# A change to a kernel

A Trainium2 kernel in raw Bass. Each change is traced through the code before it is run; then its result is given, and at the end why.

## The inputs

From the reference program:

~~~python
D_MODEL = 1024
BATCH = 1
SEQ = 512
DEPTH = 1
CHUNK = 64
EPS = 1e-6
ROPE_THETA = 10000.0
N_BRANCH = 3
D_BRANCH = 1024
MLSTM_HEADS = 4
MLSTM_HD = 256
D_MLSTM = MLSTM_HEADS * MLSTM_HD
CONV_W = 4
MLSTM_F_BIAS = 3.0
DSA_HEADS = 8
DSA_HD = 128
D_DSA = DSA_HEADS * DSA_HD
IDX_HEADS = 8
IDX_HD = 64
DSA_TOPK = 256
Q_BLOCK = 128
N_MEM = 256
MEM_HEADS = 4
MEM_HD = 256
D_MEM = MEM_HEADS * MEM_HD
SPLITS = (2 * D_MLSTM, D_MLSTM, 2 * MLSTM_HEADS, D_MLSTM, D_MLSTM,
          D_DSA, D_DSA, D_DSA, D_DSA, IDX_HEADS * IDX_HD, IDX_HD, IDX_HEADS,
          D_MEM, D_MEM, N_BRANCH * D_MODEL)
D_IN = (2 * D_MLSTM + D_MLSTM + 2 * MLSTM_HEADS + D_MLSTM + D_MLSTM
        + 4 * D_DSA + IDX_HEADS * IDX_HD + IDX_HD + IDX_HEADS
        + 2 * D_MEM + N_BRANCH * D_MODEL)
kernel_name = 'hybrid_mlstm_dsa_memxattn_block'
_drawn_inputs = setup_inputs
def setup_inputs(seed: int = 0) -> dict:
    key = jax.random.key(seed)
    ks = jax.random.split(key, 18)
    f32 = jnp.float32
    nrm = lambda k, shape, scale: jax.random.normal(k, shape, f32) * scale
    gain = lambda k, shape: 1.0 + 0.02 * jax.random.normal(k, shape, f32)
    x = jax.random.normal(ks[0], (BATCH, SEQ, D_MODEL), f32)
    mem = jax.random.normal(ks[1], (BATCH, N_MEM, D_MODEL), f32)
    offsets = jax.random.randint(ks[2], (BATCH, 1), 0, 1024, dtype=jnp.int32)
    positions = offsets + jnp.arange(SEQ, dtype=jnp.int32)[None, :]
    gate_off = jnp.array([0.0, MLSTM_F_BIAS], f32)[None, :, None]
    return {
        'x': x,
        'mem': mem,
        'positions': positions,
        'norm_g': gain(ks[3], (DEPTH, D_MODEL)),
        'mem_norm_g': gain(ks[4], (DEPTH, D_MODEL)),
        'w_in': nrm(ks[5], (DEPTH, D_MODEL, D_IN), D_MODEL ** -0.5),
        'conv_w': nrm(ks[6], (DEPTH, CONV_W, 2 * D_MLSTM), CONV_W ** -0.5),
        'conv_b': nrm(ks[7], (DEPTH, 2 * D_MLSTM), 0.01),
        'mlstm_gate_b': gate_off + nrm(ks[8], (DEPTH, 2, MLSTM_HEADS), 0.1),
        'mlstm_norm_g': gain(ks[9], (DEPTH, MLSTM_HEADS, MLSTM_HD)),
        'dsa_q_norm_g': gain(ks[10], (DEPTH, DSA_HD)),
        'dsa_k_norm_g': gain(ks[11], (DEPTH, DSA_HD)),
        'mem_q_norm_g': gain(ks[12], (DEPTH, MEM_HD)),
        'mem_k_norm_g': gain(ks[13], (DEPTH, MEM_HD)),
        'w_mem_kv': nrm(ks[14], (DEPTH, D_MODEL, 2 * D_MEM), D_MODEL ** -0.5),
        'w_branch': nrm(ks[15], (DEPTH, N_BRANCH, D_BRANCH, D_MODEL), D_BRANCH ** -0.5),
        'w_out': nrm(ks[16], (DEPTH, D_MODEL, D_MODEL), D_MODEL ** -0.5),
    }
def setup_inputs(seed=0):
    import zlib
    import numpy as np
    out = dict(_drawn_inputs(seed))
    spreads = {}
    factors = {'norm_g': 6.448,
     'mem_norm_g': 8.0,
     'conv_b': 8.0,
     'mlstm_norm_g': 8.0,
     'dsa_q_norm_g': 8.0,
     'dsa_k_norm_g': 8.0,
     'mem_q_norm_g': 8.0,
     'mem_k_norm_g': 8.0}
    for name, (base, spread) in spreads.items():
        noise = np.random.default_rng([zlib.crc32(name.encode()), seed]).standard_normal(out[name].shape)
        drawn = base * np.exp(spread * noise) if base else spread * noise
        out[name] = __import__('jax').numpy.asarray(drawn.astype(out[name].dtype))
    for name, factor in factors.items():
        out[name] = (out[name] * factor).astype(out[name].dtype)
    return out
~~~

## The kernel

This version passes the check below. Parts that the changes do not touch are left out, as marked.

~~~python
from contextlib import ExitStack
import numpy as np
import concourse.bass as bass
from concourse import mybir
F32 = mybir.dt.float32
F32R = mybir.dt.float32r
I32 = mybir.dt.int32
ALU = mybir.AluOpType
ACT = mybir.ActivationFunctionType
AX = mybir.AxisListType.X
P = 128
S = 512
D = 1024
TT = S // P
KT = D // P
KH = KT // 2
MEM = 256
MT = MEM // P
CONV = 4
X_TILES = (1, 2, 3, 0)
# ... lines 21 to 27 stand in the diff
M_HEADS, M_HD = 4, 256
TOPK = 128
EPS = 1e-6
ARENA = 9472
P_BLOCKS = 13
# ... lines 33 to 44 left out
I_COLS = I_HD + I_HEADS + 2 * A_HEADS
# ... lines 46 to 71 left out
KV_PANEL, IDX_PANEL = (0, 1, 2, 4), 3
# ... lines 73 to 82 left out
class Steps:
    def __init__(self, eng, sem):
        self.eng, self.sem, self.n, self.turn, self.base, self.per = eng, sem, 0, None, 0, 0
# ... lines 86 to 94 left out
        self.turn, self.per, self.base, self.entered = turn, per, self.n - first * per, self.n
# ... lines 96 to 99 left out
        self.turn = None
def hybrid_block(nc, x, mem, positions, norm_g, mem_norm_g, w_in, conv_w, conv_b, mlstm_gate_b,
# ... lines 102 to 104 left out
    with ctx:
        def sb(name, shape, dt=F32):
            return ctx.enter_context(nc.sbuf_tensor(name, shape, dt))
        def sem(name):
            return ctx.enter_context(nc.semaphore(name))
# ... lines 110 to 112 left out
        w_hi = sb("w_hi", [P, 2, KH, S], F32R)
        w_lo = sb("w_lo", [P, 2, KH, S], F32R)
        y_hi = sb("y_hi", [P, KT, S], F32R)
        y_lo = sb("y_lo", [P, KT, S], F32R)
        yF = sb("yF", [P, KT * S])
# ... lines 118 to 123 left out
        cols = sb("cols", [P, 92])
        gqk = sb("gqk", [P, 2])
# ... lines 126 to 136 left out
        def rounded(name, at, n):
            return nc.alloc_sbuf_tensor_at(name, [P, n], F32R, offset=at)
        x_in = yF[:, :].rearrange("p (t n) -> p t n", t=TT)
        mem_in = merged[:, 0:MT * D].rearrange("p (t n) -> p t n", t=MT)
        g_row = arena[:, 0:D]
        memg_rows = arena[0:KT, D:D + P]
        memg_col = cols[:, 0:KT]
        x_sc = arena[:, 2 * D:4 * D].rearrange("p (b n) -> p b n", b=2)
        junk = arena[:, 4 * D:5 * D]
        idx2_raw = arena[:, 8 * D - KT * I_COLS:8 * D].rearrange("p (k n) -> p k n", k=KT)
        vec_rows = arena[0:92, 5 * D:5 * D + P]
        gain_rows = arena[:, 7 * D + P:7 * D + 3 * P]
        y_flat = [y[:, :, :].rearrange("p k n -> p (k n)") for y in (y_hi, y_lo)]
# ... lines 150 to 156 stand in the diff
        ang = arena[:, 6 * D:6 * D + 256]
        turns = arena[:, 6 * D + 256:6 * D + 512]
        cosd = arena[:, 6 * D + 512:6 * D + 768].rearrange("p (t n) -> p t n", t=TT)
        sind = arena[:, 6 * D + 768:7 * D].rearrange("p (t n) -> p t n", t=TT)
        invf = arena[:, 7 * D:7 * D + 64]
        pos_i = small[:, 0:4].bitcast(I32)
# ... lines 163 to 222 left out
        scratch = small2[0:1, 48:52]
        banks = [ctx.enter_context(nc.psum_tensor(f"proj{b}", [P, S], F32)) for b in range(4)]
        att = [ctx.enter_context(nc.psum_tensor(f"att{b}", [P, S], F32)) for b in range(4)]
        x_landed = [sem(f"x_landed{t}") for t in range(TT)]
        mem_landed = [sem(f"mem_landed{n}") for n in range(2 * MT)]
        g_landed, memg_landed, memg_turned = sem("g_landed"), sem("memg_landed"), sem("memg_turned")
        memg_copied, mem_hi = sem("memg_copied"), sem("mem_hi")
        half_turned, half_hi, half_lo = sem("half_turned"), sem("half_hi"), sem("half_lo")
        piece_landed = [None if j in LAST_PIECES else sem(f"piece_landed{j}") for j in range(len(PIECES))]
        ident_set = sem("ident_set")
        small_landed, vec_landed, ang_landed = sem("small_landed"), sem("vec_landed"), sem("ang_landed")
        w_landed, idx2_landed = [sem("w_landed0"), sem("w_landed1")], sem("idx2_landed")
        w_hi_done, w_lo_done, w_used = sem("w_hi_done"), sem("w_lo_done"), sem("w_used")
        w_first_hi, w_first_lo = sem("w_first_hi"), sem("w_first_lo")
        idx2_hi_done, idx2_lo_done = sem("idx2_hi_done"), sem("idx2_lo_done")
        proj_done = [sem(f"proj_done{b}") for b in range(4)]
# ... lines 239 to 242 left out
        x_turned, xT_hi, xT_lo = sem("x_turned"), sem("xT_hi"), sem("xT_lo")
        vec_turned, vec_copied = sem("vec_turned"), sem("vec_copied")
        ang_ready, sincos, tabs32, tabs_ready = sem("ang_ready"), sem("sincos"), sem("tabs32"), sem("tabs_ready")
# ... lines 246 to 252 left out
        logits, relued, summed = sem("logits"), sem("relued"), sem("summed")
# ... lines 254 to 275 left out
        a_scale, a_hnd, a_turned, a_y, a_ozd = (sem("a_scale"), sem("a_hnd"), sem("a_turned"), sem("a_y"),
                                                sem("a_ozd"))
        g_merged, ones_set = sem("g_merged"), sem("ones_set")
        ys_hi, ys_lo = sem("ys_hi"), sem("ys_lo")
        x_again, out_sent = sem("x_again"), sem("out_sent")
# ... lines 281 to 286 stand in the diff
            return w[k0 * P:(k0 + KH) * P, bass.ds(c0, n)].rearrange("(k p) n -> p k n", p=P)
        wi, wkv, wo = w_in[0], w_mem_kv[0], w_out[0]
        wb = [w_branch[0, j] for j in range(3)]
        def turns_of(eng, steps, n, per, body):
            body(0, True, False)
# ... lines 292 to 299 left out
        def _(sp):
            def load(p, parts):
                for kh in range(2):
                    sp.wait_ge(w_lo_done, p * 2 + (kh - 1))
                    at = 0
                    for w, c0, n in parts:
                        sp.dma_start(w_raw[:, kh, :, at:at + n], w_cols(w, kh * KH, c0, n)).then_inc(w_landed[kh], 16)
                        at += n
            def load_half(p, w, c0, kh):
                sp.wait_ge(w_lo_done, p * 2 + kh - 1)
                sp.dma_start(w_raw[:, kh], w_cols(w, kh * KH, c0, 512)).then_inc(w_landed[kh], 16)
            def load_x(tiles):
                for t in tiles:
                    sp.dma_start(x_in[:, t], x[0, t * P:(t + 1) * P, :]).then_inc(x_landed[t], 16)
            def load_mem(n):
                m, half = half_tile(n)
                at = slice(half * 512, (half + 1) * 512)
                sp.dma_start(mem_in[:, m, at], mem[0, m * P:(m + 1) * P, at]).then_inc(mem_landed[n], 16)
            def load_piece(j, c0):
                kh, k0, k1 = PIECES[j]
                sp.dma_start(w_raw[:, kh, k0:k1, :], wkv[(kh * KH + k0) * P:(kh * KH + k1) * P, c0:c0 + 512]
                             .rearrange("(k p) n -> p k n", p=P))\
# ... lines 322 to 344 stand in the diff
                sp.dma_start(vec_rows[80:88, :], mlstm_norm_g[0].rearrange("h (b n) -> (h b) n", n=P)).then_inc(vec_landed, 16)
                sp.dma_start(vec_rows[88:90, :], mem_q_norm_g[0].rearrange("(b n) -> b n", n=P)).then_inc(vec_landed, 16)
                sp.dma_start(vec_rows[90:92, :], mem_k_norm_g[0].rearrange("(b n) -> b n", n=P)).then_inc(vec_landed, 16)
                sp.dma_start(gain_rows[:, 0:P], dsa_q_norm_g.partition_broadcast(P)).then_inc(small_landed, 16)
                sp.dma_start(gain_rows[:, P:2 * P], dsa_k_norm_g.partition_broadcast(P)).then_inc(small_landed, 16)
                sp.dma_start(gate_b, mlstm_gate_b[0].rearrange("k h -> h k")).then_inc(small_landed, 16)
            load(IDX_PANEL, [(wi, C_QI, 512)])
            load(KV_PANEL[3], [(wkv, 3 * 512, 512)])
            with sp.Fori(0, M_HEADS) as h:
                load(h + MS[0], [(wi, h * M_HD + C_QM, M_HD), (wi, h * M_HD + C_ZM, M_HD)])
            with sp.Fori(0, B_HEADS) as h:
                load(h * 2 + BS[0], [(wi, h * P + (C_QB + c * D), P) for c in range(3)])
                load(h * 2 + (BS[0] + 1), [(wi, h * P + C_ZB, P), (wi, h * P + (C_GATE + 2 * D), P), (wb[2], h * P, P)])
            with sp.Fori(0, A_HEADS) as h:
# ... lines 359 to 365 left out
            sp.wait_ge(ys_lo, 3 * KT)
            for t in range(TT):
                sp.dma_start(x_in[:, t], x[0, t * P:(t + 1) * P, :]).then_inc(x_again, 16)
            with sp.Fori(0, 2) as c:
                load(c + OUT[0], [(wo, c * 512, 512)])
            for c in range(2):
                for t in range(TT):
                    sp.wait_ge(bank_empty[t], OUT[2][t] + c + 1)
                    sp.dma_start(out[0, t * P:(t + 1) * P, c * 512:(c + 1) * 512],
                                 x_in[:, t, c * 512:(c + 1) * 512]).then_inc(out_sent, 16)
            sp.wait_ge(out_sent, 16 * 2 * TT)
        @block.tensor
        def _(pe):
            mm, turn = nc.tensor.matmul, nc.tensor.transpose
# ... lines 380 to 391 left out
            def panel(p, blocks, hooks=None):
                hooks = hooks or {}
                slot = 0
                for kh in range(2):
                    pe.wait_ge(w_lo_done, p * 2 + (kh + 1))
                    for n, (b, used, lhs, rhs, width, before) in enumerate(blocks):
# ... lines 398 to 406 left out
                        if kh == 1:
                            ins.then_inc(proj_done[b], 1)
                        elif n == len(blocks) - 1:
                            ins.then_inc(w_used, 1)
            def w_as_lhs(c0):
                return lambda kh: [lambda k, k0, w=w: w[:, kh, k, c0:c0 + P] for w in (w_hi, w_lo)]
            def w_as_rhs(n):
                return lambda kh: [lambda k, k0, w=w: w[:, kh, k, 0:n] for w in (w_hi, w_lo)]
            def tokens(pair, t):
                return lambda kh: [lambda k, k0, w=w: w[:, k0 + k, t * P:(t + 1) * P] for w in pair]
            def all_tokens(pair):
                return lambda kh: [lambda k, k0, w=w: w[:, k0 + k, :] for w in pair]
            hT, yT = (hT_hi, hT_lo), (y_hi, y_lo)
            def y_split(times):
                return [(ys_lo, (times - 1) * KT + (kh + 1) * KH) for kh in range(2)]
            def turn_tile(n):
                tile, half = half_tile(n)
                if n < 2 * MT:
                    pe.wait_ge(mem_landed[n], 16)
                else:
                    pe.wait_ge(x_scaled, tile - MT + 1)
                if n in (2, 3):
                    pe.wait_ge(xT_lo, n - 1)
# ... lines 430 to 440 stand in the diff
            def vector_transposes():
                pe.wait_ge(vec_landed, 16 * 5)
                pe.wait_ge(xT_lo, 9)
                turn(att[2][:, 0:92], vec_rows, ident[0:92, 0:92]).then_inc(vec_turned, 1)
            def ki_transposes():
                pe.wait_ge(bank_empty[NARROW_BANK], 2)
                pe.wait_ge(xT_lo, 10)
                for t in range(TT):
                    ins = turn(att[3][:, t * I_COLS:(t + 1) * I_COLS], kiF[:, t * P:(t + 1) * P],
                               ident[0:I_COLS, 0:I_COLS])
                ins.then_inc(ki_turned, 1)
            def gates_to_rows():
                pe.wait_ge(gates_copied, 1)
                pe.wait_ge(xT_lo, 12)
# ... lines 455 to 459 left out
            def k_transposes():
                pe.wait_ge(k_low, 1)
                pe.wait_ge(gates_read, 1)
                pe.wait_ge(vec_copied, 1)
# ... lines 464 to 479 left out
            def logit(u):
# ... lines 481 to 489 left out
                mm(att[u % 3][:, 0:n], q, idxT[6][:, 0:n], start=True, stop=False)
                mm(att[u % 3][:, 0:n], q, idxT[7][:, 0:n], start=False, stop=True).then_inc(logits, 1)
            def some(call, lo, hi):
                return [lambda u=u: call(u) for u in range(lo, hi)]
            memT = (memT_hi, memT_lo)
            def kv_panel(i, hooks, by_piece=(None, None)):
                p = KV_PANEL[i]
                for kh in range(2):
                    if by_piece[kh] is None:
                        pe.wait_ge(w_lo_done, 2 * p + kh + 1)
                    for m in range(MT):
                        slot = 2 * kh + m
                        for hook in hooks.get(slot, ()):
                            hook()
# ... lines 504 to 513 stand in the diff
                            ins.then_inc(proj_done[b], 1)
                        elif m == MT - 1:
                            ins.then_inc(w_used, 1)
            def warm(n):
                for _ in range(n):
                    turn(att[3][:, 0:P], ident[:, :], ident[:, :])
            pe.wait_ge(ident_set, 1)
            warm(WARM_TURNS[0])
            pe.wait_ge(memg_landed, 16)
# ... lines 523 to 531 stand in the diff
            vector_transposes()
            pe.wait_ge(idx2_lo_done, 1)
            pe.wait_ge(bank_empty[NARROW_BANK], 1)
            for kh in range(2):
                pe.wait_ge(xT_lo, 11 + kh)
                ins = products(banks[NARROW_BANK][0:I_COLS, :],
                               [lambda k, k0, w=w: w[:, k0 + k, :] for w in (idx2_hi, idx2_lo)],
                               all_tokens(hT)(kh), kh * KH, kh == 0, kh == 1)
            ins.then_inc(proj_done[NARROW_BANK], 1)
            idx_mid = {(1, 0): [ki_transposes], (1, 1): [gates_to_rows],
                       (3, 1): some(logit, 2, 4) + some(q_transposes, 2, 3)}
            idx_before = {(2, 1): [k_transposes], (3, 0): some(q_transposes, 0, 2), (3, 1): some(logit, 0, 2)}
            for t in range(1, TT):
                b = IDX_BANKS[t]
                for kh in range(2):
                    pe.wait_ge(w_lo_done, 2 * IDX_PANEL + kh + 1)
# ... lines 548 to 553 left out
                    if kh == 1:
                        ins.then_inc(proj_done[b], 1)
                    elif t == TT - 1:
                        ins.then_inc(w_used, 1)
# ... lines 558 to 676 left out
            def a_spread_max(h):
# ... lines 678 to 681 left out
                mm(att[0][:, :], pick[:, 0, :], maxrow, start=True, stop=True).then_inc(a_spread, 1)
# ... lines 683 to 745 left out
        def _(act):
            A_ = nc.scalar.activation
            steps = Steps(act, act_step)
            def split_hi(p, kh, loads, n, before=None):
                act.wait_ge(w_landed[kh], loads * 16)
                if kh == 1 and before is not None:
                    act.wait_ge(proj_done[before[0]], before[1])
                elif kh == 0 and not (isinstance(p, int) and p == 0):
                    act.wait_ge(w_used, p)
                A_(w_hi[:, kh, :, 0:n], w_raw[:, kh, :, 0:n], ACT.Copy).then_inc(w_hi_done, 1)
            def split_y(src, tiles=range(KT)):
                for k in tiles:
                    A_(y_hi[:, k, :], src[:, k * S:(k + 1) * S], ACT.Copy).then_inc(ys_hi, 1)
            def square(i):
                if i < MT:
                    act.wait_ge(mem_landed[i], 16)
                    act.wait_ge(mem_landed[MT + i], 16)
                else:
                    act.wait_ge(x_landed[X_TILES[i - MT]], 16)
                if i:
                    act.wait_ge(x_ssq, i)
                src = mem_in[:, i] if i < MT else x_in[:, X_TILES[i - MT]]
                A_(junk, src, ACT.Square, accum_out=xss[:, i:i + 1]).then_inc(x_ssq, 1)
            def mem_high(n):
# ... lines 770 to 786 stand in the diff
                act.wait_ge(x_turned, n + 1)
                i, half = half_tile(n)
                c = X_TILES[i - MT]
                A_(hT_hi[:, half * 4:half * 4 + 4, c * P:(c + 1) * P],
                   att[TURN_BANK[n]][:, :].rearrange("p (k n) -> p k n", k=4), ACT.Copy).then_inc(xT_hi, 1)
            def piece_high(j):
                kh, k0, k1 = PIECES[j]
                if j in LAST_PIECES:
                    act.wait_ge(w_landed[kh], LAST_PIECES[j])
                else:
                    act.wait_ge(piece_landed[j], 16)
                if j == 6:
                    act.wait_ge(w_used, 1)
                A_(w_hi[:, kh, k0:k1, :], w_raw[:, kh, k0:k1, :], ACT.Copy)\
                    .then_inc(w_hi_done if j in LAST_PIECES else w_first_hi, 1)
# ... lines 802 to 808 left out
            def kv_evac(i, m):
                b = 2 * (i % 2) + m
                act.wait_ge(proj_done[b], KV_BANK_USES[i] + 1)
                if i == 0:
                    act.wait_ge(x_rstd, m + 1)
                if i < 2:
                    A_(km_raw[:, m * D + i * 512:m * D + (i + 1) * 512], banks[b][:, :], ACT.Copy, scale=xrs[:, m:m + 1])\
                        .then_inc(bank_empty[b], 1)
                else:
                    if i == 2 and m == 0:
                        act.wait_ge(x_turned, 12)
# ... lines 820 to 843 stand in the diff
            square(1)
            split_hi(1, 1, 2, 512, (1, 1))
            kv_evac(0, 0)
# ... lines 847 to 852 stand in the diff
            square(3)
# ... lines 854 to 862 stand in the diff
            A_(idx2_hi, idx2_raw, ACT.Copy).then_inc(idx2_hi_done, 1)
            high(10)
# ... lines 865 to 879 stand in the diff
                    .then_inc(q_high, 1)
            def idx_copy(f):
                n = (2, 3, 4, 5, 6, 7, 0, 1)[f]
                act.wait_ge(idx_turned, n + 1)
                A_(idxT[f], att[(3, 0, 3, 3, 3, 3, 1, 2)[f]][:, :], ACT.Copy).then_inc(idx_copied, 1)
            def gate_copies():
                act.wait_ge(ki_turned, 1)
                k4 = att[3][:, 0:TT * I_COLS].rearrange("p (t n) -> p t n", t=TT)
                A_(wi8, k4[:, :, I_HD:I_HD + I_HEADS], ACT.Copy, scale=float(np.float32(I_HEADS ** -0.5)))
                A_(ifr, k4[:, :, I_HD + I_HEADS:I_COLS], ACT.Copy).then_inc(gates_copied, 1)
            def k_highs():
                act.wait_ge(ki_rotated, 1)
                for d in range(2):
                    ins = A_(k_pair[:, :, 0, d].bitcast(F32R), ki_rot, ACT.Copy)
                ins.then_inc(k_high, 1)
            def relus(lo, hi):
# ... lines 896 to 904 stand in the diff
                km_square(n)
            k_highs()
            km_square(7)
            act.wait_ge(gate_abs, 1)
            steps.then(A_(rows[:, 3], rows[:, 2], ACT.Exp, scale=-1.0))
# ... lines 910 to 916 left out
            split_hi(KV_PANEL[3], 0, 5, 512)
# ... lines 918 to 939 left out
            def m_evac(h, first):
                for e in range(2):
                    act.wait_ge(proj_done[e], h + (MS[2][e] + 1))
                    if first and e == 0:
                        act.wait_ge(vec_copied, 2)
# ... lines 945 to 948 left out
                for e in range(2):
                    b = 2 + e
                    act.wait_ge(proj_done[b], h + (MS[2][b] + 1))
                    if not first and e == 0:
                        act.wait_ge(m_y, h * 2)
                    A_(m_zs[:, e, :], banks[b][:, :], ACT.Silu).then_inc(bank_empty[b], 1)
            def m_body(h, first, last):
                p = h + MS[0]
                split_hi(p, 1, h * 2 + (MS[1] + 2), 512, (3, h + MS[2][3]))
                if first:
                    for g in range(M_HEADS):
                        act.wait_ge(km_turned, g + 1)
                        A_(kmT[:, g, :], att[g][:, :], ACT.Copy).then_inc(km_ready, 1)
# ... lines 962 to 980 left out
            def b_raw_copies(h, first):
                for t in range(TT):
                    act.wait_ge(proj_done[t], h * (2, 2, 2, 1)[t] + (BS[2][t] + 1))
# ... lines 984 to 988 left out
                    A_(b_raw[:, t, :], banks[t][:, 0:384], ACT.Copy).then_inc(bank_empty[t], 1)
                    if first and t == 1:
                        act.wait_ge(m_y, 2 * M_HEADS)
                        act.wait_ge(xT_lo, 2 * (TT + MT))
# ... lines 993 to 995 left out
            def b_values_high(h):
                act.wait_ge(bank_empty[3], h + (BS[2][3] + 1))
                A_(b_vh, b_raw[:, :, 2 * P:3 * P], ACT.Copy).then_inc(b_vhigh, 1)
# ... lines 999 to 1005 left out
            def b_body(h, first, last):
# ... lines 1007 to 1024 left out
                act.wait_ge(proj_done[0], h * 2 + (BS[2][0] + 2))
                if not first:
                    act.wait_ge(b_y, h)
                A_(b_zs, banks[0][:, :], ACT.Silu).then_inc(bank_empty[0], 1)
                act.wait_ge(proj_done[1], h * 2 + (BS[2][1] + 2))
# ... lines 1030 to 1035 left out
                A_(b_kT[0][:, :], att[1][:, :], ACT.Copy).then_inc(b_khigh, 1)
            turns_of(act, steps, B_HEADS, 0, b_body)
            def a_norm(h):
# ... lines 1039 to 1044 left out
                for t in range(TT):
                    A_(a_hn[:, t, :], att[t][:, 0:A_HD], ACT.Copy, scale=a_s[:, t:t + 1]).then_inc(a_hnd, 1)
# ... lines 1047 to 1054 left out
            def a_weights_high(h):
                for s in range(TT):
                    act.wait_ge(a_atd, h * 4 + (s + 1))
                    at = slice(st_off(s), st_off(s + 1))
                    A_(a_ath[:, at], a_at[:, at], ACT.Copy).then_inc(a_athigh, 1)
            def a_body(h, first, last):
# ... lines 1061 to 1076 left out
                for b in range(4):
                    src = (a_qT if b < 2 else a_kT)[:, b % 2, :]
                    dst = a_qh[:, b * S:(b + 1) * S] if b < 2 else a_kh[b - 2][:, :]
                    A_(dst, src, ACT.Copy).then_inc(a_qkhigh, 1)
# ... lines 1081 to 1085 left out
                for e in range(2):
                    act.wait_ge(proj_done[e], h * 3 + (AS[2][e] + 2))
                    A_(a_o[:, e, :], banks[e][:, :], ACT.Sigmoid).then_inc(bank_empty[e], 1)
                for e in range(2):
                    act.wait_ge(proj_done[2 + e], h * 3 + (AS[2][2 + e] + 2))
                    A_(a_oz[:, e, :], banks[2 + e][:, :], ACT.Silu).then_inc(bank_empty[2 + e], 1)
# ... lines 1092 to 1094 left out
                for t in range(TT):
                    act.wait_ge(proj_done[t], h * 3 + (AS[2][t] + 3))
                    A_(a_vh[:, t, 0:A_HD], banks[t][:, 0:A_HD], ACT.Copy).then_inc(a_vhigh, 1)
            turns_of(act, steps, A_HEADS, 0, a_body)
            def gates(sec, j, n):
                for b in range(2):
                    act.wait_ge(proj_done[b], j + (sec[2][b] + 1))
                    if not (isinstance(n, int) and n == 0):
                        act.wait_ge(g_merged, n * 2 + (b - 1))
                    A_(sig[:, b], banks[b][:, :], ACT.Sigmoid).then_inc(bank_empty[b], 1)
# ... lines 1105 to 1118 left out
            def split_branch_a():
                act.wait_ge(a_y, 2 * A_HEADS)
                act.wait_ge(proj_done[3], GA[2][3])
                split_y(yF)
            def split_merged():
                act.wait_ge(g_merged, 14)
                act.wait_ge(proj_done[3], OUT[2][3])
# ... lines 1126 to 1136 left out
        def _(dve):
# ... lines 1138 to 1140 left out
            def split_lo(p, kh, n):
                dve.wait_ge(w_hi_done, p * 2 + (kh + 1))
                V.tensor_tensor(w_lo[:, kh, :, 0:n], w_raw[:, kh, :, 0:n], w_hi[:, kh, :, 0:n].bitcast(F32),
                                ALU.subtract).then_inc(w_lo_done, 1)
            def split_y(src, times, tiles=range(KT)):
                for k in tiles:
                    dve.wait_ge(ys_hi, (times - 1) * KT + k + 1)
                    V.tensor_tensor(y_lo[:, k, :], src[:, k * S:(k + 1) * S], y_hi[:, k, :].bitcast(F32),
                                    ALU.subtract).then_inc(ys_lo, 1)
            V.memset(ones[:, :], 1.0)
            V.memset(minus_half[:, :], -0.5).then_inc(consts, 1)
            def variance(i):
                dve.wait_ge(x_ssq, i + 1)
                V.tensor_scalar(xss[:, i:i + 1], xss[:, i:i + 1], 1.0 / D, EPS, ALU.mult, ALU.add).then_inc(x_var, 1)
            def x_scale(i):
                dve.wait_ge(x_rstd, i + 1)
                if i == MT:
                    dve.wait_ge(g_landed, 16)
                if i >= MT + 2:
                    dve.wait_ge(x_turned, 2 * (i - 1))
                V.scalar_tensor_tensor(x_sc[:, i % 2, :], x_in[:, X_TILES[i - MT]], xrs[:, i:i + 1], g_row,
# ... lines 1162 to 1178 stand in the diff
            def low(n):
                dve.wait_ge(xT_hi, n + 1 - 2 * MT)
                i, half = half_tile(n)
                c = X_TILES[i - MT]
                at = (slice(None), slice(half * 4, half * 4 + 4), slice(c * P, (c + 1) * P))
                V.tensor_tensor(hT_lo[at], att[TURN_BANK[n]][:, :].rearrange("p (k n) -> p k n", k=4),
                                hT_hi[at].bitcast(F32), ALU.subtract).then_inc(xT_lo, 1)
            def piece_low(j):
                kh, k0, k1 = PIECES[j]
                if j in LAST_PIECES:
                    dve.wait_ge(w_hi_done, 1 + sorted(LAST_PIECES).index(j))
                elif j:
                    dve.wait_ge(w_first_hi, pieces_to(j) - 1)
                V.tensor_tensor(w_lo[:, kh, k0:k1, :], w_raw[:, kh, k0:k1, :], w_hi[:, kh, k0:k1, :].bitcast(F32),
                                ALU.subtract).then_inc(w_lo_done if j in LAST_PIECES else w_first_lo, 1)
            dve.wait_ge(memg_turned, 1)
            V.tensor_copy(memg_col, att[2][:, 0:KT]).then_inc(memg_copied, 1)
            dve.wait_ge(memg_copied, 1)
            dve.wait_ge(piece_landed[0], 16)
            then(V.tensor_copy(w_hi[:, 0, 0:1, :], w_raw[:, 0, 0:1, :]))
# ... lines 1199 to 1241 stand in the diff
            then(V.tensor_tensor(ang3, invf.unsqueeze(1).to_broadcast([P, TT, 64]),
                                 pos_f.unsqueeze(2).to_broadcast([P, TT, 64]), ALU.mult))
            then(V.tensor_scalar(turns, ang, INV_2PI, ROUNDER, ALU.mult, ALU.add))
            then(V.tensor_scalar(turns, turns, -ROUNDER, None, ALU.add))
            for part in (TWO_PI_HI, TWO_PI_MID, TWO_PI_LO):
                then(V.scalar_tensor_tensor(ang, turns, -part, ang, ALU.mult, ALU.add))
            then(V.tensor_scalar(turns, ang, float(np.pi / 2), float(-2 * np.pi), ALU.is_gt, ALU.mult))
# ... lines 1249 to 1254 stand in the diff
                V.tensor_scalar(kss, kss, 1.0 / M_HD, EPS, ALU.mult, ALU.add).then_inc(km_var, 1)
            def km_norm():
                dve.wait_ge(km_rstd, 1)
                km3 = km_raw.rearrange("p (g n) -> p g n", n=M_HD)
                V.tensor_tensor(km3, km3, krs.unsqueeze(2).to_broadcast([P, MT * M_HEADS, M_HD]),
                                ALU.mult).then_inc(km_normed, 1)
            dve.wait_ge(sincos, 2)
            for src, src32 in ((cosd, cos32), (sind, sin32)):
                for half in range(2):
                    V.tensor_copy(src32[:, :, half * 32:(half + 1) * 32],
# ... lines 1265 to 1276 left out
            def rotate_queries(t):
                b = IDX_BANKS[t]
                dve.wait_ge(proj_done[b], IDX_BANK_USES[t] + 1)
# ... lines 1280 to 1285 left out
            def q_lows(t):
                dve.wait_ge(q_high, t + 1)
                V.tensor_tensor(q_pair[t][:, :, 1], qi_rot[:, t].rearrange("p (h n) -> p h n", h=I_HEADS),
                                q_pair[t][:, :, 0], ALU.subtract).then_inc(q_low, 1)
# ... lines 1290 to 1311 left out
            def gate_scans():
                dve.wait_ge(gate_ln, 1)
                then(V.scalar_tensor_tensor(rows[:, 1], rows[:, 1], 0.0, rows[:, 3], ALU.min, ALU.subtract))
                then(V.memset(rows[:, 2], 1.0))
                then(V.tensor_tensor_scan(rows[:, 3], rows[:, 2], rows[:, 1], 0.0, ALU.mult, ALU.add))
                then(V.tensor_tensor(rows[:, 0], rows[:, 0], rows[:, 3], ALU.subtract))
                then(V.tensor_tensor_scan(maxrow, rows[:, 0], rows[:, 0], 0.0, ALU.max, ALU.max))
                V.tensor_tensor(rows[:, 1], rows[:, 3], maxrow, ALU.add).then_inc(gate_rows, 1)
            def sums(lo, hi):
                for u in range(lo, hi):
                    t, h = u // I_HEADS + 1, u % I_HEADS
                    acc = score[:, off(t):off(t + 1)]
                    dve.wait_ge(relued, u + 1)
                    r = relu[:, u % 2, 0:(t + 1) * P]
                    if h == 0:
                        V.tensor_scalar(acc, r, wi8[:, t, 0:1], None, ALU.mult).then_inc(summed, 1)
                    else:
                        V.scalar_tensor_tensor(acc, r, wi8[:, t, h:h + 1], acc, ALU.mult, ALU.add).then_inc(summed, 1)
                    dve.wait_ge(summed, u + 1)
                    if h == I_HEADS - 1:
                        then(V.memset(score[0:64, off(t) + t * P + 64:off(t + 1)], NEG))
            rotate_keys()
# ... lines 1334 to 1341 left out
            split_lo(KV_PANEL[3], 0, 512)
# ... lines 1343 to 1376 left out
            def m_probs(h):
                for g in range(2):
                    dve.wait_ge(m_pturned, h * 2 + (g + 1))
                    V.tensor_copy(m_pT[:, :, g * 2 * P:(g + 1) * 2 * P],
                                  att[3 - 3 * g][:, :].rearrange("p (m n) -> p m n", m=MT)).then_inc(m_pcopied, 1)
# ... lines 1382 to 1437 left out
            def b_probs(h):
                for t in range(TT):
# ... lines 1440 to 1442 left out
                    V.tensor_tensor(pl, att[(t + 2) % 4][:, 0:(t + 1) * P].rearrange("p (s n) -> p s n", n=P),
                                    ph.bitcast(F32), ALU.subtract).then_inc(b_pcopied, 1)
            def b_finish(h):
                dve.wait_ge(b_out, h + 1)
                dve.wait_ge(bank_empty[0], h * 2 + (BS[2][0] + 2))
                V.tensor_tensor(yF[:, bass.ds(h * S, S)], att[2][:, :], b_zs, ALU.mult).then_inc(b_y, 1)
# ... lines 1449 to 1549 left out
            def a_body(h, first, last):
# ... lines 1551 to 1585 left out
                for s in range(TT):
                    dve.wait_ge(a_athigh, h * 4 + (s + 1))
                    at = slice(st_off(s), st_off(s + 1))
# ... lines 1589 to 1690 left out
def kernel(**inputs):
# ... lines 1692 to 1697 left out
    half = B_HD // 2
# ... lines 1699 to 1709 left out
~~~

## The check

Each version is built for the chip and then run in the instruction-level simulator with its race detector on. The run must end, and the outputs must be finite and agree with the reference within bounds. A version can fail by a data race, a semaphore race, a deadlock, NaN or inf, wrong values, a read of memory that it has not written, or a refusal by the build. The simulator fills memory that was never written with NaN and refuses most reads of bytes that still belong to an earlier tile.

## Change 1, to the kernel above

~~~diff
--- before.py
+++ after.py
@@ -21,7 +21,9 @@
 TURN_BANK = (0, 1, 0, 1, 2, 3, 0, 1, 2, 3, 0, 1)
 PIECES = ((0, 0, 1), (0, 1, 2), (0, 2, 3), (0, 3, 4), (1, 0, 2), (1, 2, 4), (0, 0, 2), (0, 2, 4))
 LAST_PIECES = {3: 16, 5: 16, 7: 32}
-WARM_TURNS = (8, 10)
+RELUS = 4
+FIRST_BANKS = ((0, 1), (2, 3))
+WARM_TURNS = (8, 7)
 A_HEADS, A_HD = 4, 256
 B_HEADS, B_HD = 8, 128
 I_HEADS, I_HD = 8, 64
@@ -150,7 +152,7 @@
         memT_hi, memT_lo = [y[:, 0:KT * MEM].rearrange("p (k n) -> p k n", k=KT) for y in y_flat]
         idx2_hi, idx2_lo = [y[:, KT * MEM:KT * (MEM + I_COLS)].rearrange("p (k n) -> p k n", k=KT) for y in y_flat]
         idxT = [y[:, KT * MEM + f * S:KT * MEM + (f + 1) * S] for y in y_flat for f in range(4)]
-        relu = yF[:, 2048:3072].rearrange("p (b n) -> p b n", b=2)
+        relu = yF[:, 0:2048].rearrange("p (b n) -> p b n", b=RELUS)
         cos32 = yF[:, 3072:3328].rearrange("p (t n) -> p t n", t=TT)
         sin32 = yF[:, 3328:3584].rearrange("p (t n) -> p t n", t=TT)
         ki_rot = yF[:, 3584:3840].rearrange("p (t n) -> p t n", t=TT)
@@ -281,6 +283,8 @@
         block = ctx.enter_context(nc.Block())
         def pieces_to(j):
             return sum(1 for i in range(j + 1) if i not in LAST_PIECES)
+        def turn_bank(n, k):
+            return att[FIRST_BANKS[n][k // 2] if n < MT else TURN_BANK[n]]
         def half_tile(n):
             return (n % 2, n // 2) if n < 2 * MT else (n // 2, n % 2)
         def w_cols(w, k0, c0, n):
@@ -322,23 +326,27 @@
                     .then_inc(w_landed[kh] if j in LAST_PIECES else piece_landed[j], 16)
             load_mem(0)
             load_piece(0, 0)
+            load_mem(1)
             load_piece(1, 0)
             load_piece(2, 0)
             load_piece(3, 0)
+            load_mem(2)
+            load_mem(3)
             load_piece(4, 0)
             load_piece(5, 0)
             sp.wait_ge(w_lo_done, 1)
             load_piece(6, 512)
             load_piece(7, 512)
             load_half(KV_PANEL[1], wkv, 512, 1)
+            with nc.allow_non_contiguous_dma(reason="a few columns of vectors"):
+                sp.dma_start(pos_i, pos_cols).then_inc(ang_landed, 16)
+                sp.dma_start(invf, inv_freq.partition_broadcast(P)).then_inc(ang_landed, 16)
             load_half(KV_PANEL[2], wkv, 2 * 512, 0)
             sp.dma_start(g_row, norm_g.partition_broadcast(P)).then_inc(g_landed, 16)
             load_x(X_TILES[:1])
             load_half(KV_PANEL[2], wkv, 2 * 512, 1)
             load_x(X_TILES[1:])
             with nc.allow_non_contiguous_dma(reason="a few columns of vectors"):
-                sp.dma_start(pos_i, pos_cols).then_inc(ang_landed, 16)
-                sp.dma_start(invf, inv_freq.partition_broadcast(P)).then_inc(ang_landed, 16)
                 sp.dma_start(idx2_raw, w_idx2).then_inc(idx2_landed, 16)
                 sp.dma_start(vec_rows[0:64, :], conv_w[0].rearrange("j (b n) -> (j b) n", n=P)).then_inc(vec_landed, 16)
                 sp.dma_start(vec_rows[64:80, :], conv_b[0].rearrange("(b n) -> b n", n=P)).then_inc(vec_landed, 16)
@@ -430,11 +438,11 @@
                 if n >= 6:
                     pe.wait_ge(xT_lo, n - 3)
                 if n == 1:
-                    pe.wait_ge(xT_lo, 1)
+                    pe.wait_ge(memg_copied, 1)
                 for k in range(4):
-                    if n == 0 and k == 2:
+                    if n < MT and k == 2:
                         ins.then_inc(half_turned, 1)
-                    ins = turn(att[1 if n == 0 and k >= 2 else TURN_BANK[n]][:, k * P:(k + 1) * P],
+                    ins = turn(turn_bank(n, k)[:, k * P:(k + 1) * P],
                                (mem_in[:, tile] if n < 2 * MT else x_sc[:, tile % 2])
                                [:, (half * 4 + k) * P:(half * 4 + k + 1) * P], ident[:, :])
                 ins.then_inc(x_turned, 1)
@@ -504,10 +512,6 @@
                         b = 2 * (i % 2) + m
                         if kh == 0:
                             pe.wait_ge(bank_empty[b], KV_BANK_USES[i])
-                        if i == 0 and slot == 0:
-                            pe.wait_ge(half_lo, 1)
-                        elif i == 0:
-                            pe.wait_ge(xT_lo, slot + 1)
                         ins = products(banks[b][:, :], tokens(memT, m)(kh), w_as_rhs(512)(kh), kh * KH, kh == 0, kh == 1,
                                        by_piece[kh] if m == 0 else None, hooks.get(slot + 0.5, ()))
                         if kh == 1:
@@ -523,9 +527,23 @@
             turn(att[2][:, 0:KT], memg_rows, ident[0:KT, 0:KT]).then_inc(memg_turned, 1)
             turn_tile(0)
             warm(WARM_TURNS[1])
-            kv_panel(0, {0.5: some(turn_tile, 1, 3), 1.5: some(turn_tile, 3, 4)},
-                     ([[(w_first_lo, 1)], [(w_first_lo, 2)], [(w_first_lo, 3), (xT_lo, 1)], [(w_lo_done, 1)]],
-                      [[(w_first_lo, 4)], [], [(w_lo_done, 2)], []]))
+            def first_products(m, k0, k1, waits):
+                for k in range(k0, k1):
+                    for wait in waits.get(k, ()):
+                        pe.wait_ge(*wait)
+                    for j, (a, b) in enumerate(((0, 0), (0, 1), (1, 0))):
+                        ins = mm(banks[m][:, :], memT[a][:, k, m * P:(m + 1) * P], (w_hi, w_lo)[b][:, k // KH, k % KH, :],
+                                 start=(k == 0 and j == 0), stop=(k == KT - 1 and j == 2))
+                return ins
+            turn_tile(1)
+            first_products(0, 0, 2, {0: [(w_first_lo, 1), (half_lo, 1)], 1: [(w_first_lo, 2)]})
+            first_products(1, 0, 2, {0: [(half_lo, 2)]})
+            turn_tile(2)
+            first_products(0, 2, 4, {2: [(w_first_lo, 3), (xT_lo, 1)], 3: [(w_lo_done, 1)]})
+            turn_tile(3)
+            first_products(1, 2, 4, {2: [(xT_lo, 2)]}).then_inc(w_used, 1)
+            first_products(0, 4, 8, {4: [(w_first_lo, 4), (xT_lo, 3)], 6: [(w_lo_done, 2)]}).then_inc(proj_done[0], 1)
+            first_products(1, 4, 8, {4: [(xT_lo, 4)]}).then_inc(proj_done[1], 1)
             kv_panel(1, {}, ([[(w_first_lo, 5)], [], [(w_lo_done, 3)], []], None))
             kv_panel(2, {1: some(turn_tile, 4, 6), 2: some(turn_tile, 6, 8), 3: some(turn_tile, 8, 10),
                          3.5: some(turn_tile, 10, 12)})
@@ -770,17 +788,16 @@
                 i, half = half_tile(n)
                 if n == 0:
                     act.wait_ge(memg_copied, 1)
-                if n == 0:
-                    act.wait_ge(half_turned, 1)
+                if n < MT:
+                    act.wait_ge(half_turned, n + 1)
                 else:
                     act.wait_ge(x_turned, n + 1)
                 for k in range(4):
                     kk = half * 4 + k
-                    if n == 0 and k == 2:
+                    if n < MT and k == 2:
                         ins.then_inc(half_hi, 1)
-                        act.wait_ge(x_turned, 1)
-                    ins = A_(memT_hi[:, kk, i * P:(i + 1) * P],
-                             att[1 if n == 0 and k >= 2 else TURN_BANK[n]][:, k * P:(k + 1) * P], ACT.Copy,
+                        act.wait_ge(x_turned, n + 1)
+                    ins = A_(memT_hi[:, kk, i * P:(i + 1) * P], turn_bank(n, k)[:, k * P:(k + 1) * P], ACT.Copy,
                              scale=memg_col[:, kk:kk + 1])
                 ins.then_inc(mem_hi, 1)
             def high(n):
@@ -820,24 +837,15 @@
                     A_(vm[:, m, (i - 2) * 512:(i - 1) * 512], banks[b][:, :], ACT.Copy, scale=xrs[:, m:m + 1])\
                         .then_inc(bank_empty[b], 1)
             act.dma_start(memg_rows, mem_norm_g[0].rearrange("(k n) -> k n", n=P)).then_inc(memg_landed, 16)
-            act.wait_ge(memg_landed, 16)
-            A_(scratch[:, 0:1], memg_rows[0:1, 0:1], ACT.Copy)
-            def load_mem(n):
-                m, half = half_tile(n)
-                at = slice(half * 512, (half + 1) * 512)
-                act.dma_start(mem_in[:, m, at], mem[0, m * P:(m + 1) * P, at]).then_inc(mem_landed[n], 16)
-            load_mem(1)
-            load_mem(2)
-            load_mem(3)
             mem_high(0)
             piece_high(1)
+            mem_high(1)
             piece_high(2)
-            mem_high(1)
             piece_high(3)
             mem_high(2)
             piece_high(4)
+            piece_high(5)
             mem_high(3)
-            piece_high(5)
             piece_high(6)
             piece_high(7)
             square(0)
@@ -847,6 +855,9 @@
             kv_evac(0, 1)
             split_hi(2, 0, 3, 512)
             square(2)
+            act.wait_ge(ang_ready, 1)
+            A_(sind.rearrange("p t n -> p (t n)"), ang, ACT.Sin).then_inc(sincos, 1)
+            A_(cosd.rearrange("p t n -> p (t n)"), turns, ACT.Sin).then_inc(sincos, 1)
             split_hi(2, 1, 3, 512, (3, 1))
             kv_evac(1, 0)
             kv_evac(1, 1)
@@ -854,9 +865,9 @@
             high(4)
             high(5)
             square(4)
+            square(5)
             high(6)
             high(7)
-            square(5)
             high(8)
             high(9)
             act.wait_ge(idx2_landed, 16)
@@ -865,15 +876,12 @@
             high(11)
             split_hi(IDX_PANEL, 0, 4, 512)
             kv_evac(2, 0)
+            split_hi(IDX_PANEL, 1, 4, 512, (1, 2))
             for n in range(4):
                 km_square(n)
-            split_hi(IDX_PANEL, 1, 4, 512, (1, 2))
             kv_evac(2, 1)
             act.wait_ge(proj_done[NARROW_BANK], 2)
             A_(kiF, banks[NARROW_BANK][0:I_COLS, :], ACT.Copy).then_inc(bank_empty[NARROW_BANK], 1)
-            act.wait_ge(ang_ready, 1)
-            A_(sind.rearrange("p t n -> p (t n)"), ang, ACT.Sin).then_inc(sincos, 1)
-            A_(cosd.rearrange("p t n -> p (t n)"), turns, ACT.Sin).then_inc(sincos, 1)
             def q_highs(t):
                 act.wait_ge(qi_rotated, t + 1)
                 A_(q_pair[t][:, :, 0].bitcast(F32R), qi_rot[:, t].rearrange("p (h n) -> p h n", h=I_HEADS), ACT.Copy)\
@@ -896,9 +904,9 @@
                 for u in range(lo, hi):
                     t = u // I_HEADS + 1
                     act.wait_ge(logits, u + 1)
-                    if u >= 2:
-                        act.wait_ge(summed, u - 1)
-                    A_(relu[:, u % 2, 0:(t + 1) * P], att[u % 3][:, 0:(t + 1) * P], ACT.Relu,
+                    if u >= RELUS:
+                        act.wait_ge(summed, u - RELUS + 1)
+                    A_(relu[:, u % RELUS, 0:(t + 1) * P], att[u % 3][:, 0:(t + 1) * P], ACT.Relu,
                        scale=I_HD ** -0.5).then_inc(relued, 1)
             gate_copies()
             for n in range(4, 7):
@@ -1162,17 +1170,17 @@
                                        ALU.mult, ALU.mult).then_inc(x_scaled, 1)
             def mem_low(n):
                 i, half = half_tile(n)
-                if n == 0:
-                    dve.wait_ge(half_hi, 1)
+                if n < MT:
+                    dve.wait_ge(half_hi, n + 1)
                 else:
                     dve.wait_ge(mem_hi, n + 1)
                 for k in range(4):
                     kk = half * 4 + k
-                    if n == 0 and k == 2:
+                    if n < MT and k == 2:
                         ins.then_inc(half_lo, 1)
-                        dve.wait_ge(mem_hi, 1)
+                        dve.wait_ge(mem_hi, n + 1)
                     ins = V.scalar_tensor_tensor(memT_lo[:, kk, i * P:(i + 1) * P],
-                                                 att[1 if n == 0 and k >= 2 else TURN_BANK[n]][:, k * P:(k + 1) * P],
+                                                 turn_bank(n, k)[:, k * P:(k + 1) * P],
                                                  memg_col[:, kk:kk + 1],
                                                  memT_hi[:, kk, i * P:(i + 1) * P].bitcast(F32), ALU.mult, ALU.subtract)
                 ins.then_inc(xT_lo, 1)
@@ -1199,43 +1207,18 @@
             piece_low(0)
             mem_low(0)
             piece_low(1)
+            mem_low(1)
             piece_low(2)
-            mem_low(1)
             piece_low(3)
             mem_low(2)
             piece_low(4)
+            piece_low(5)
             mem_low(3)
-            piece_low(5)
             piece_low(6)
             piece_low(7)
             variance(0)
             variance(1)
             split_lo(1, 1, 512)
-            split_lo(2, 0, 512)
-            variance(2)
-            x_scale(2)
-            split_lo(2, 1, 512)
-            variance(3)
-            x_scale(3)
-            low(4)
-            low(5)
-            variance(4)
-            x_scale(4)
-            low(6)
-            low(7)
-            variance(5)
-            x_scale(5)
-            low(8)
-            low(9)
-            dve.wait_ge(idx2_hi_done, 1)
-            V.tensor_tensor(idx2_lo, idx2_raw, idx2_hi.bitcast(F32), ALU.subtract).then_inc(idx2_lo_done, 1)
-            low(10)
-            low(11)
-            split_lo(IDX_PANEL, 0, 512)
-            dve.wait_ge(vec_turned, 1)
-            V.tensor_copy(cols[:, :], att[2][:, 0:92]).then_inc(vec_copied, 1)
-            dve.wait_ge(vec_copied, 1)
-            V.tensor_tensor(gqk[:, :], cols[:, 88:90], cols[:, 90:92], ALU.mult).then_inc(vec_copied, 1)
             dve.wait_ge(ang_landed, 16 * 2)
             then(V.tensor_copy(pos_f, pos_i))
             ang3 = ang.rearrange("p (t n) -> p t n", t=TT)
@@ -1249,6 +1232,31 @@
             then(V.scalar_tensor_tensor(turns, ang, float(np.pi / 2), turns, ALU.add, ALU.add))
             V.tensor_scalar(ang, ang, PI_IN, -PI_IN, ALU.min, ALU.max)
             V.tensor_scalar(turns, turns, PI_IN, -PI_IN, ALU.min, ALU.max).then_inc(ang_ready, 1)
+            split_lo(2, 0, 512)
+            variance(2)
+            x_scale(2)
+            split_lo(2, 1, 512)
+            variance(3)
+            x_scale(3)
+            low(4)
+            variance(4)
+            low(5)
+            x_scale(4)
+            variance(5)
+            low(6)
+            low(7)
+            x_scale(5)
+            low(8)
+            low(9)
+            dve.wait_ge(idx2_hi_done, 1)
+            V.tensor_tensor(idx2_lo, idx2_raw, idx2_hi.bitcast(F32), ALU.subtract).then_inc(idx2_lo_done, 1)
+            low(10)
+            low(11)
+            split_lo(IDX_PANEL, 0, 512)
+            dve.wait_ge(vec_turned, 1)
+            V.tensor_copy(cols[:, :], att[2][:, 0:92]).then_inc(vec_copied, 1)
+            dve.wait_ge(vec_copied, 1)
+            V.tensor_tensor(gqk[:, :], cols[:, 88:90], cols[:, 90:92], ALU.mult).then_inc(vec_copied, 1)
             split_lo(IDX_PANEL, 1, 512)
             def km_variance():
                 dve.wait_ge(km_squared, 8)
~~~

### Trace

1. Hunks in order.
 - Constants: RELUS = 4, FIRST_BANKS = ((0,1),(2,3)), second warm count 10→7.
 - `relu`: yF[2048:3072] in two slots becomes yF[0:2048] in four slots of 512.
 - `turn_bank`: tiles 0 and 1 go to att[0]/att[1] and att[2]/att[3].
 - SP: loads of all four mem pieces; angle loads (pos_i, invf) move ahead of panel 2.
 - PE: `turn_tile` waits, half_turned for n<2; kv_panel loses its i==0 waits; `first_products` replaces kv_panel(0).
 - ACT: mem_high halves, mem loads and the scratch activation removed, reordered pieces, earlier Sin, square(5), split_hi(IDX_PANEL, 1), relus on u % RELUS.
 - - DVE: mem_low halves, reordered pieces, angle block moved earlier, variance(4)/(5) moved.

2. Does turn_tile(1) overwrite att[2] while DVE reads the gains there? `if n == 1: pe.wait_ge(memg_copied, 1)` puts it after `V.tensor_copy(memg_col, att[2][:, 0:KT])`. The 7 warm turns write att[3] earlier on the same queue, and the Trainium skill's PSUM page says matmuls complete in program order. Closed.

3. Do PE, ACT and DVE meet in one bank for tiles 0 and 1? ACT reads att[0] after half_turned 1 while PE writes att[1]. For tile 1 it reads att[2] after half_turned 2 while PE writes att[3]. DVE starts att[2] at half_hi 2, when ACT has moved to att[3], and takes att[3] only after mem_hi 2. turn_tile(2) waits xT_lo 1 before att[0]; turn_tile(3) waits xT_lo 2 before att[1]. Tiles 4 and 5 return to att[2] and att[3] after a first_products call has waited xT_lo 4. No shared bank is left open.

4. Are first_products' operands ready? Non-last pieces 0,1,2,4,6 give w_first_lo 1..5. k=0 waits 1, k=1 waits 2, k=2 waits 3, k=3 waits w_lo_done 1, k=4 waits w_first_lo 4 (piece 4 covers k=4,5), k=6 waits w_lo_done 2. memT for k=0,1 waits half_lo 1 (m=0) or 2 (m=1); k=2,3 wait xT_lo 1 or 2; k=4..7 wait xT_lo 3 or 4. start is set once per bank, at k=0, and the two interleaved groups sit in banks[0] and banks[1]. w_used 1 comes after m=1, k=3, the last read of half 0; proj_done[0] and [1] each rise once, as before.

5. Do the start-up waits form a cycle? mem_high(2) needs x_turned 3, which needs w_first_lo 2 and half_lo 2; those come from piece 1 and mem_low(1), earlier on ACT and DVE. turn_tile(3) follows a wait on w_lo_done 1, from piece 3, which both engines place before tile 2. piece_high(6) needs w_used 1, which needs xT_lo 2 and turn_tile(3) only. SP issues all mem loads before `sp.wait_ge(w_lo_done, 1)`. There is no cycle.

6. Can the moved angle block stall? Its loads follow load_half(KV_PANEL[1], ..., 1), whose wait is w_lo_done 2, already met before split_lo(1,1). ACT waits ang_ready after square(2); split_hi(2,1), which DVE needs later, follows it, but DVE's angle block needs nothing after square(2). The printed views ang, turns, cosd and sind at 6D..7D and invf at 7D miss junk (4D), x_sc (2D..4D) and idx2_raw (7552 up). Some arena views are left out, so no more is claimed for them.

7. Do variance(4) and (5) wait on later work? variance(4) needs square(4), after high(5), which needs x_turned 6 and so x_scaled 1, already given. variance(5) needs square(5), now ahead of high(6). x_scale(5) waits x_turned 8, from x_scaled 2; tile 10 alone needs x_scaled 4. split_hi(IDX_PANEL, 1) waits proj_done[1] at 2, which panel 2 raises without the km squares. These orders hold.

8. Are the new relu bytes free? yF[0:2048] is x tiles 0 and 1, last read by x_scale(5) and x_scale(2). The logits that relus wait for depend on projections of all the scaled tiles. Other views of yF in the left-out lines cannot be checked. Slot width 512 holds (t+1)*P at t=3.

9. Do both sides of relu use the same slot? ACT now writes `relu[:, u % RELUS, 0:(t + 1) * P]`. The consumer in `sums` is printed as `r = relu[:, u % 2, 0:(t + 1) * P]`, and no hunk reaches it.
 - u=0: ACT slot 0, DVE slot 0. u=1: slot 1 on both.
 - u=2: ACT slot 2, DVE slot 0, which still holds u=0's relu.
 - u=3: ACT slot 3, DVE slot 1.
 - u=4: ACT slot 0, DVE slot 0.
 - u=6: ACT slot 2, DVE slot 0, which holds u=4.
 - u=23: ACT slot 3, DVE slot 1.
 So half of the head terms enter `score` from another head's relu.

10. Is that stale read also unordered? For u=4, ACT waits logits 5 and `act.wait_ge(summed, u - RELUS + 1)` = summed 1, which only shows that sum 0 is done. It then writes yF[0:256] (t=1, 256 columns). DVE's sum 2 reads the same 256 columns after relued 3 and reports summed 3. By the printed waits, ACT does not wait for summed 3 before the write, and the DVE read waits for nothing from u=4. Can logits 5 carry the order? Logit 4 writes att[1], used before by relu 1, so that reuse needs relued 2, not summed 3; the head of `logit` is left out, but no printed line ties it to summed 3. The old wait, summed u-1 = 3 at u=4, would have covered this read. By the printed waits, the pair u=5 with sum 3, in slot 1, repeats it.

11. Weighing. The start-up rewrite, its bank sharing and its waits hold. The relu ring does not: the writer cycles through four slots and the reader through two. Wrong index scores, and through them possibly a wrong top-k choice, would follow on any schedule. By the printed waits, the read and write of slot 0 at u=2/u=4 are unordered; such a pair comes during the run, before any output comparison, and the race detector looks at just such a pair. The forecast is a data race first, with wrong values as the next candidate if left-out waits happen to order the two engines.

Verdict before the run: it fails with a data race (chance of passing: 3 in 100).

### Result

The version failed with a data race.

~~~text
RaceCondition: Single-core race (core 0)
READ(yF) without proper synchronization with prior op WRITE(yF) which is Activation instruction #87, but this READ is only synchronized with Activation instructions through #84.
Prior Instruction I-4233 : ACT Activation wait:S[summed]>=5 out=[dt.float32@yF_set:[[4096, 128], [1, 384]]] in=[dt.float32@att2_set:[[512, 128], [1, 384]], 0, 0.125, 0] func=ActivationFunctionType.Relu  update:S[relued]++1
Current Instruction I-5214 : DVE TensorScalarPtr wait:S[relued]>=7 out=[dt.float32@score_set+128:[[1280, 128], [1, 256]]] in=[dt.float32@yF_set:[[4096, 128], [1, 256]], dt.float32@small_set+50:[[192, 128], [1, 1]], dt.float32@score_set+128:[[1280, 128], [1, 256]]] op0=AluOpType.mult reverse0=False op1=AluOpType.add reverse1=False apply_transpose=False is_tensor_scalar_addr=False is_scalar_tensor_tensor=True is_tensor_tensor_scan=False negate_second_output=False  update:S[summed]++1
~~~

## Trying a fix

Step 9 found it: the reader in `sums` kept `u % 2`. The prior ACT write, `summed` >= 5 and 384 columns, is u=8 in slot 0; the DVE read, `relued` >= 7 and 256 columns, is u=6, also in slot 0. By the printed waits, step 10's u=4 pair has the same form.

~~~diff
--- before.py
+++ after.py
@@ -1331,5 +1331,5 @@
                     acc = score[:, off(t):off(t + 1)]
                     dve.wait_ge(relued, u + 1)
-                    r = relu[:, u % 2, 0:(t + 1) * P]
+                    r = relu[:, u % RELUS, 0:(t + 1) * P]
                     if h == 0:
                         V.tensor_scalar(acc, r, wi8[:, t, 0:1], None, ALU.mult).then_inc(summed, 1)
~~~

With both sides on `u % RELUS`, sum u reads the slot relu u wrote, after `relued` u + 1. Relu u reuses the slot of u - 4 and waits for `summed` u - 3, exactly that sum's completion. No count or allocation changes. The remaining risk is a left-out view of yF[0:2048], or a left-out wait sized for the old two slots, which this stop could have hidden. The run had already passed the start-up, so passing is likely. Chance of passing: 87 in 100.

The patched version passed the check.

The passing run confirms that matching the reader's modulus to the four slots removes the race, and that the moved start-up raised no fault in the simulator; the patched version was not run on a chip. The patch cures the fault: each sum now reads its own relu, no wait is added, and the four-slot overlap is kept. The left-out yF views and waits named as a risk raised no fault.

## Why change 1 failed

The rule comes from the code: a ring's writer and reader must use the same slot count, and the writer's wait must cover the slot's real last reader. Before the change both sides used `u % 2`, and `act.wait_ge(summed, u - 1)` showed that sum u - 2, that reader, was done.

A chip would be harmed too: by the code, every u with u % 4 in {2, 3} reads another relu's data on any schedule (not run).

The trace in hindsight. The forecast was right, and steps 9 and 10 decided it.

The message names a later pair than step 11's "slot 0 at u=2/u=4", by the printed waits of the same form; the printed lines do not show why the earlier pair was not the one reported.

One side statement is false. Step 7, "tile 10 alone needs x_scaled 4": n=11 needs it as well, since half_tile(11) gives tile 5. Step 9's "which holds u=4" is not assured either: ACT may already have written u=8 to slot 0 once sum 4 is done. Nor, by the printed waits, is its "which still holds u=0's relu" at u=2: ACT may write u=4 there once sum 0 is done.

Steps 6 and 8 left arena and yF views open. The patched version's passing run supports them under the simulator only.

To carry over. When a change alters the depth of a ring buffer, check that every reader's slot index, as well as the writer's index and its reuse wait, takes the new depth; a reader left at the old modulus reads the wrong slot on some turns and can escape the wait.
